# A change to a kernel

A Trainium2 kernel in raw Bass. Each change is traced through the code before it is run; then its result is given, and at the end why.

## The inputs

From the reference program:

~~~python
D_MODEL = 1024
BATCH = 1
SEQ = 256
DEPTH = 2
MEM_LEN = 256
EPS = 1e-6
Q_BLOCK = 128
A_HEADS = 8
A_QK_DIM = 64
A_V_DIM = 2 * A_QK_DIM
A_WIDTH = A_HEADS * A_V_DIM
B_WIDTH = D_MODEL // 2
CONV_W = 3
C_HEADS = 12
C_DIM = 128
C_WIDTH = C_HEADS * C_DIM
X_HEADS = 4
X_DIM = 128
X_WIDTH = X_HEADS * X_DIM
EVEN_MIX = A_WIDTH + B_WIDTH + X_WIDTH
ODD_MIX = C_WIDTH + X_WIDTH
EVEN_IN = 4 * A_WIDTH + 4 * B_WIDTH + 2 * X_WIDTH
ODD_IN = 4 * C_WIDTH + C_HEADS + 2 * X_WIDTH
DEPTH_2 = 1
GRID_W = 64
CTX_LEN = 256
HEAD_DIM = 64
ATTN_HEADS = 8
ATTN_KV_HEADS = 2
GQA_GROUP = ATTN_HEADS // ATTN_KV_HEADS
RET_HEADS = 8
ATTN_WIDTH = ATTN_HEADS * HEAD_DIM
KV_WIDTH = ATTN_KV_HEADS * HEAD_DIM
RET_WIDTH = RET_HEADS * HEAD_DIM
MIX_WIDTH = ATTN_WIDTH + RET_WIDTH
IN_PROJ_WIDTH = ATTN_WIDTH + 2 * KV_WIDTH + 4 * RET_WIDTH
FFN_HIDDEN = -(-8 * D_MODEL // (3 * 256)) * 256
N_MOD = 6
QBLOCK = 128
RET_CHUNK = 128
ROPE_BASE = 10000.0
ATTN_SCALE = HEAD_DIM ** -0.5
def setup_inputs(seed=0):
    out = dict(first_inputs(seed))
    for name, value in second_inputs(seed + 1).items():
        if name != "x":
            out[name + "_2"] = value
    return out
def setup_inputs(seed=0):
    import zlib
    import numpy as np
    out = dict(_drawn_inputs(seed))
    spreads = {}
    factors = {'e_norm_g': 3.112,
     'e_a_q_norm_g': 8.0,
     'e_a_k_norm_g': 8.0,
     'e_a_out_norm_g': 7.789,
     'e_b_conv_b': 8.0,
     'e_x_q_norm_g': 8.0,
     'e_x_k_norm_g': 8.0,
     'e_mem_norm_g': 8.0,
     'o_norm_g': 8.0,
     'o_c_q_norm_g': 8.0,
     'o_c_k_norm_g': 8.0,
     'o_x_q_norm_g': 8.0,
     'o_x_k_norm_g': 8.0,
     'o_mem_norm_g': 8.0,
     'g_post_mix_2': 200.0,
     'g_pre_ffn_2': 86.31,
     'g_post_ffn_2': 190.879,
     'q_norm_g_2': 64.0,
     'k_norm_g_2': 64.0,
     'ctx_2': 3.382,
     'c_ctx_2': 3.86,
     'b_mod_2': 8.0,
     'g_pre_mix_2': 8.0,
     'ret_decay_fwd_2': 8.0,
     'ret_decay_bwd_2': 8.0}
    for name, (base, spread) in spreads.items():
        noise = np.random.default_rng([zlib.crc32(name.encode()), seed]).standard_normal(out[name].shape)
        drawn = base * np.exp(spread * noise) if base else spread * noise
        out[name] = __import__('jax').numpy.asarray(drawn.astype(out[name].dtype))
    for name, factor in factors.items():
        out[name] = (out[name] * factor).astype(out[name].dtype)
    return out
~~~

## The kernel

This version passes the check below. Parts that the changes do not touch are left out, as marked.

~~~python
import math
from contextlib import ExitStack
import numpy as np
import concourse.bass as bass
from concourse import mybir
F32 = mybir.dt.float32
F32R = mybir.dt.float32r
ACT = mybir.ActivationFunctionType
ALU = mybir.AluOpType
AX = mybir.AxisListType
P = 128
D = 1024
T = 256
NT = T // P
KT = D // P
CW = 512
SUBK = 2
PAIRK, PW = 4, 256
RAWK = 2
RAW_SLOTS, SPLIT_SLOTS, LEAD = 6, 4, 3
# ... lines 21 to 23 left out
EVEN_Y, ODD_Y, MIX_Y = 2048, 2048, 1024
# ... lines 25 to 41 left out
    at, out = 0, []
# ... lines 43 to 46 left out
    first = np.concatenate(out, axis=1)
# ... lines 48 to 57 left out
    return first, ret, np.ascontiguousarray(np.concatenate([cc, ss], axis=1))
class Step:
    def __init__(self, kind, panel=None, sub=None, h=None, src=None, dst=None, waits=(), xn=None, ready=None,
                 key=None, scale=None, bias=None, half=None, tile=None, gs=None, c=None, h_evac=None, gate=None,
                 gate_tile=None, tiles=None, prev_s=None, part=None, what=None, after=0, rows=0, chunk=None,
                 u=None, ctx=None, prev=None, mod_read=None, bias_done=None, which=None, mod_sb=None,
                 v_evac=None, g=None, rope_done=None, qfb=None, prev_o=None, qkT_sb=None, m_ready=None,
                 am_ready=None, ret_sb=None, gate_ready=None, first=None, sq_ready=None, both=False, summed=None, q=0):
        self.kind, self.on, self.free = kind, {}, {}
        self.panel, self.sub, self.h, self.src, self.dst, self.waits = panel, sub, h, src, dst, waits
        self.xn, self.ready, self.key, self.scale, self.bias, self.half = xn, ready, key, scale, bias, half
        self.tile, self.gs, self.c, self.h_evac, self.gate = tile, gs, c, h_evac, gate
        self.gate_tile, self.tiles, self.prev_s, self.part = gate_tile, tiles, prev_s, part
        self.what, self.after, self.rows, self.chunk, self.u, self.ctx = what, after, rows, chunk, u, ctx
        self.prev, self.mod_read, self.bias_done, self.which, self.mod_sb = prev, mod_read, bias_done, which, mod_sb
        self.v_evac, self.g, self.rope_done, self.qfb, self.prev_o = v_evac, g, rope_done, qfb, prev_o
        self.qkT_sb, self.m_ready, self.am_ready, self.ret_sb = qkT_sb, m_ready, am_ready, ret_sb
        self.gate_ready, self.first, self.sq_ready = gate_ready, first, sq_ready
        self.both, self.summed, self.q = both, summed, q
class Panel:
    def __init__(self, w, col, ncols, src, orient, kts):
        self.w, self.col, self.ncols, self.src, self.orient, self.kts = w, col, ncols, src, orient, kts
class Sub:
# ... lines 81 to 87 stand in the diff
class Head:
    def __init__(self, type, g, j, tile, ready, gain=None, rows=None, part=0, base=0, kT_sb=None):
        self.type, self.g, self.j, self.tile, self.ready = type, g, j, tile, ready
        self.gain, self.rows, self.part, self.base, self.kT_sb = gain, rows, part, base, kT_sb
# ... lines 92 to 94 left out
class Plan:
    def __init__(self):
        self.steps = []
        self.count = {}
        self.subs = []
        self.busy = {}
        self.acc_uses = 0
        self.src = {}
        self.tile_ready = {}
# ... lines 104 to 110 stand in the diff
        self.summed = {}
        self.gated = {}
        self.chunks = []
        self.pending = {}
        self.put_off = []
    def tick(self, st, *names):
        for n in names:
            self.count[n] = self.count.get(n, 0) + 1
            st.on[n] = self.count[n]
        if "ms_ready" in names and st.kind != "pv":
            st.ms_before, self.stat_ms = self.stat_ms, st.on["ms_ready"]
    def step(self, kind, **kw):
        st = Step(kind, **kw)
        self.steps.append(st)
        return st
    def uses(self, st, bank, by):
        st.free[bank] = self.busy.get(bank)
        self.busy[bank] = (by, st.on[by])
    def next_acc(self, st, by):
        st.acc = self.acc_uses % 2
# ... lines 131 to 133 left out
    def panel(self, w, col, ncols, src, evac, orient="tok", kts=KT, opened=False, order=None, put_off=False, heads_first=False, **kw):
        pan = Panel(w, col, ncols, src, orient, kts)
        pan.heads_first = heads_first
        ev = Step("evac_" + evac, panel=pan, **kw)
        ticks = {"norm": ("sq_ready", "ms_ready", "rstd_ready", "qk_evac"), "copy": ("v_evac",),
                 "gate": ("tanh_ready", "gate_ready"), "conv_h": ("v_evac",), "conv_c": ("conv_u",),
                 "conv_b": ("v_evac",), "conv_z": ("tanh_ready", "gate_ready"),
                 "resid": ("resid_done", "resid_done", "sq_ready", "sq_ready"), "forget": ("forget_sb",),
                 "rope": ("rope_done",), "normrope": ("sq_ready", "ms_ready", "rstd_ready", "norm_mid", "rope_done"),
                 "ctxkv": ("sq_ready", "ms_ready", "rstd_ready", "norm_mid", "v_evac", "rope_done"),
                 "latkv": ("sq_ready", "ms_ready", "rstd_ready", "norm_mid", "v_evac", "rope_done"),
                 "mix": ("sq_ready", "sq_ready", "v_evac", "v_evac"), "end": (), "ffa": ("ff_lo", "ff_sum", "tanh_ready", "gate_ready"), "ffb": ("ff_lo", "ff_sum", "ytmp_ready", "yhi_ready", "y_ready")}
        frees = {"norm": "qk_evac", "copy": "v_evac", "gate": "gate_ready", "conv_h": "v_evac", "conv_c": "conv_u",
                 "conv_b": "v_evac", "conv_z": "gate_ready", "resid": "resid_done", "forget": "forget_sb",
                 "rope": "rope_done", "normrope": "norm_mid", "ctxkv": "v_evac", "latkv": "v_evac",
                 "mix": "v_evac", "end": None, "ffa": "ff_sum", "ffb": "ff_sum"}
        pan.ev, pan.ticks, pan.frees = ev, ticks[evac], frees[evac]
        pan.acc = self.acc_uses % 2
        pan.free_acc = self.busy.get(("acc", pan.acc))
        self.acc_uses += 1
        pan.done = 0
        pan.put_off = put_off
        if not opened:
            for a, b in order or [(0, kts)]:
                self.parts(pan, a, b)
        return ev
    def parts(self, pan, first, end):
        subk = PAIRK if pan.orient == "pair" else SUBK
        for k0 in range(first, end, subk):
            nk = min(subk, end - k0)
            first = pan.done == 0
            pan.done += nk
            waits = []
            if first:
                waits += [pan.free_acc] if pan.free_acc else []
            if pan.src in self.src:
                turned, per = self.src[pan.src]
# ... lines 171 to 173 left out
            sub = Sub(len(self.subs), pan, k0, nk, first, pan.done == pan.kts, waits)
# ... lines 175 to 180 left out
                self.steps.append(Step("sub", sub=sub, tile=0))
                self.amid.pop(self.pos)()
                self.steps.append(Step("sub", sub=sub, tile=1))
# ... lines 184 to 187 left out
            if sub.last:
                ev = pan.ev
# ... lines 190 to 214 left out
    def at(self, pos, make, rank=0):
        self.later.setdefault(max(pos, self.pos), []).append((rank, len(self.steps), make))
    def run_due(self, pos):
        for _, _, make in sorted(self.later.pop(pos, []), key=lambda x: x[0]):
# ... lines 219 to 223 left out
        st = self.step("rows_norm", src=src, dst=dst, waits=waits, both=both, summed=summed)
# ... lines 225 to 232 left out
    def transposed(self, norm, key, scale, bias=None, pos=None, banks=("s0", "s1", "tp", "o")):
# ... lines 234 to 256 left out
    def transposed_by_k(self, xn, ready, key, scale, bias, pull=()):
        banks = ("s0", "s1", "tp", "o")
        self.fresh = 2
        st = self.step("rows_T0", xn=xn, ready=ready[0])
        for b in banks:
            st.free[b] = self.busy.get(b)
        turned = []
# ... lines 264 to 281 left out
    def group_last(self, n):
        *ahead, last = self.subs[-n:]
        for x in ahead:
            x.pair = "first"
        last.pair = ahead
        for x in self.subs[-n:]:
            if n > 2:
                x.hold = ahead[0].i + LEAD
# ... lines 290 to 329 stand in the diff
        if not st.apart:
            self.steps.append(st)
        for x in ends:
            self.tick(st, "sq_ready", "v_evac")
            self.busy[("acc", x.acc)] = ("v_evac", st.on["v_evac"])
# ... lines 335 to 342 stand in the diff
        st = self.step("mix_add", part=rows.part, first=rows)
        st.halves = halves
        self.tick(st, *["post_done"] * halves)
        return st
    def row_stat(self, part, src, *waits):
        st = self.step("row_stat", part=part, src=src, waits=waits)
        self.tick(st, *["sq_ready"] * len(waits), "ms_ready", "rstd_ready")
        self.uses(st, "scr", "sq_ready")
        return st
    def row_scale(self, stat, dst, dve=(0,), act=(1,)):
        st = self.step("row_scale", part=stat.part, first=stat, dst=dst)
        st.dve, st.act = dve, act
        done = {}
        for halves, name in ((dve, "rows_ready"), (act, "rows_act")):
# ... lines 357 to 364 left out
        kind = h.type
# ... lines 366 to 381 left out
        def f3(part=0):
# ... lines 383 to 408 left out
        def due(at, make, rank=0):
# ... lines 410 to 418 left out
    def grouped(self, pos, q, lat):
# ... lines 420 to 450 left out
        def beside(n):
            if 0 <= n - 2 < 6:
                transposes(units[n - 2], 1)
            if n < 8:
                units[n].pt = {}
                st = units[n]
                before = {b: self.busy.get(b) for b in ("s0", "s1")}
                scores(st)
                st.scores.free = before
            if self.put_off:
                self.steps.append(self.put_off.pop(0))
            if 0 <= n - 2:
                output(units[n - 2])
            ahead = n in (1, 7)
            if n < 8 and not ahead:
                exps(units[n])
            if 0 <= n - 1 < 8:
                transposes(units[n - 1], 0)
            if ahead:
                exps(units[n])
            if n < 8:
                norm(units[n])
# ... lines 473 to 477 left out
        def make(half):
            st = self.step("g_q", half=half, ready=[("rope_done", q.on["rope_done"])])
            self.tick(st, "gq_ps", "gq_sb")
            self.uses(st, ("tp", "o")[half], "gq_sb")
# ... lines 482 to 485 left out
    def load(self, what, after=0, rows=0):
        st = self.step("load", what=what, after=after, rows=rows)
# ... lines 488 to 497 left out
        done = []
# ... lines 499 to 509 left out
        last = pos + (KT - 1) * stride
# ... lines 511 to 532 left out
def make_plan(stop=None):
    pl = Plan()
    def heads(kind, g, evs, base, n, tile0, gap=4, **kw):
# ... lines 536 to 541 left out
    first = pl.row_scale(stat, "g0", dve=(0, 1), act=())
# ... lines 543 to 549 left out
    W = "e_w_in"
# ... lines 551 to 579 left out
    ev = pl.panel(W, 5632, CW, "x", "conv_z", "col", tile=8)
    st = pl.step("conv", gate=ev.on["gate_ready"])
    pl.tick(st, "ytmp_ready", "yhi_ready", "y_ready")
    for k in range(8, 12):
        pl.tile_ready[k] = st.on["y_ready"]
    outs = [pl.panel("e_w_out", c * CW, CW, "y", "resid", kts=EVEN_Y // P, c=c, order=[(0, 8), (12, 16), (8, 12)])
            for c in range(2)]
# ... lines 587 to 591 left out
    st = pl.norm_rows("h", "gates", both=True, summed=outs)
# ... lines 593 to 595 left out
    pl.tile_ready = {}
    W = "o_w_in"
    pl.panel(W, 6144, 12, "x", "forget", "row")
    def forget_turn():
        st = pl.step("forget_turn")
# ... lines 601 to 605 left out
        st = pl.step("forget_sum")
# ... lines 607 to 617 left out
        st = pl.norm_rows("g2", "g2", ("loaded_ctx", 16))
# ... lines 619 to 645 left out
    outs = [pl.panel("o_w_out", c * CW, CW, "y", "resid", kts=ODD_Y // P, c=c, opened=True) for c in range(2)]
# ... lines 647 to 657 left out
    st = pl.norm_rows("h", "gates", both=True, summed=[o.panel.ev for o in outs])
# ... lines 659 to 664 left out
    pl.tile_ready = {}
    q = pl.panel(V, 0, CW, "x", "normrope")
    pl.panel(V, 1792, CW, "side", "copy", dst=("g2", 1))
    v_evac = pl.count["v_evac"]
    def ctx_state():
        st = pl.step("ctx_state", v_evac=v_evac)
# ... lines 671 to 686 left out
        st = pl.step("gqa_kT", ready=[("rope_done", lat.on["rope_done"])])
# ... lines 688 to 697 left out
    outs = [pl.panel("w_out_2", c * CW, CW, "y", "end", kts=MIX_Y // P, c=c, which=0, mod_sb=pl.count["gate_sb"],
# ... lines 699 to 705 left out
    for o in outs:
        pl.parts(o.panel, 6, 8)
    assert set(pl.chunks) == set(range(10))
    pl.tile_ready = {}
    pl.group_last(3)
    rows, add, stat, scaled = {}, {}, {}, {}
# ... lines 712 to 752 stand in the diff
    for c in range(2):
        outs.append(pl.panel("w_ffn_out", c * CW, CW, "y", ("mix", "end")[c], kts=FFN // P, c=c, which=1, mod_sb=4))
    pl.group_last(2)
    for t in range(NT):
        pl.mix_add(pl.mix_rows(outs[1:], t, 1, 4))
    pl.step("store")
    return finish(pl)
def retention(pl, rq, pos):
    turned, queries, scores, out = {}, {}, {}, {}
    def ret_q():
        st = pl.step("ret_q", rope_done=pl.count["rope_done"])
# ... lines 764 to 769 left out
    def beside(n):
        if 0 < n < 4:
            turn(n)
        if n > 0:
            o = out[n - 1] = pl.step("ret_pv", h=n - 1, am_ready=scores[n - 1].on["am_ready"],
                                     qkT_sb=queries[n - 1].on["qkT_sb"], v_evac=rq[2].on["v_evac"])
            pl.tick(o, "o_ps", "ret_cols")
            pl.uses(o, "o", "ret_cols")
        if n < 4:
            a = queries[n] = pl.step("ret_T2", h=n, prev_o=pl.count["o_ps"], qfb=queries["ready"])
            pl.tick(a, "qkT_ps", "qkT_sb")
            pl.uses(a, "tp", "qkT_sb")
            s = scores[n] = pl.step("ret_scores", h=n, prev_o=pl.count["o_ps"], qkT_sb=turned[n].on["qkT_sb"])
            pl.tick(s, "s_ps", "am_ready")
            pl.uses(s, "s0", "am_ready")
            pl.uses(s, "s1", "am_ready")
        if 0 < n < 4:
            back(n - 1)
    def back(n):
        st = pl.step("ret_back", h=n, first=out[n])
# ... lines 790 to 792 left out
        st = pl.step("ret_norm", half=half, ret_sb=pl.count["ret_sb"])
# ... lines 794 to 796 left out
        st = pl.step("ret_out", half=half, gate_ready=pl.gated[4])
# ... lines 798 to 816 left out
    for st in steps:
# ... lines 818 to 821 left out
        for n, kind, x in held:
# ... lines 823 to 854 left out
    for st in pl.steps:
        if st.kind == "sub":
            upto = st.sub.i + LEAD - (st.sub.pair not in (None, "first") or st.tile == 0)
# ... lines 858 to 867 left out
    for st in out:
# ... lines 869 to 883 left out
    pl.steps, pl.raws = out, raws
# ... lines 885 to 895 left out
def program(nc, w, out, stop=None):
    first_c, ret_c, rope_c = constants()
    pl = make_plan(stop)
    ctx = ExitStack()
    with ctx:
# ... lines 901 to 908 left out
        whi = sb("whi", [P, SPLIT_SLOTS, SUBK, CW], F32R)
        wlo = sb("wlo", [P, SPLIT_SLOTS, SUBK, CW], F32R)
        xx = sb("xx", [P, KT, 2, T], F32R)
        xhi, xlo = xx[:, :, 0, :], xx[:, :, 1, :]
# ... lines 913 to 924 left out
        gates = sb("gates", [P, 16, T])
# ... lines 926 to 972 left out
        gflat = gates[:, :, :].rearrange("p k t -> p (k t)")
# ... lines 974 to 978 left out
        gpT = gflat[:, 3072:4096].rearrange("p (k t) -> p k t", t=P)
        kfb = gflat[:, 2048:4096].rearrange("p (t h f d) -> p t h f d", t=NT, h=8, f=2)
        qfb = g2[:, 0:2048].rearrange("p (t h f d) -> p t h f d", t=NT, h=8, f=2)
        ropes = {n: g2[:, 2048 + 256 * i:2304 + 256 * i].rearrange("p (c t d) -> p c t d", c=2, t=NT)
                 for i, n in enumerate(("ret", "q", "k"))}
        growb = g2[:, 2816:2944]
        kT2 = ptb
# ... lines 986 to 992 stand in the diff
        mixed = g0[:, 0:2048].rearrange("p (t d) -> p t d", t=NT)
        post_gain = (g0[:, 2048:3072], g1[:, 0:1024])
        gate_bias = (g2[:, 0:1024], g1[:, 1024:2048])
        acc = ctx.enter_context(nc.psum_tensor("acc", [P, 4, CW], F32))
        spsum = ctx.enter_context(nc.psum_tensor("spsum", [P, 2, CW], F32))
        tp = ctx.enter_context(nc.psum_tensor("tp", [P, CW], F32))
        opsum = ctx.enter_context(nc.psum_tensor("opsum", [P, CW], F32))
        S = {n: ctx.enter_context(nc.semaphore(n)) for n in SEMS}
        def acc2(a, n=CW):
            return acc[:, 2 * a:2 * a + 2, 0:n]
        def acct(a, n=4):
            return acc[:, 2 * a:2 * a + 2, :].rearrange("p b (c t) -> p (b c) t", t=T)[:, 0:n, :]
        def bank_of(name):
            b = {"s0": spsum[:, 0, :], "s1": spsum[:, 1, :], "tp": tp[:, :], "o": opsum[:, :]}[name]
            return b.rearrange("p (k t) -> p k t", t=T)
# ... lines 1008 to 1013 left out
        def slab(buf, slot, k0, nk, n):
            if nk == PAIRK:
                return buf[:, slot, :, :].rearrange("p k n -> p (k n)").rearrange("p (k n) -> p k n", n=PW)
            return buf[:, slot, k0:k0 + nk, 0:n]
        def y_part(k0, n, lo, p0=0, p1=P):
# ... lines 1019 to 1031 left out
        def _(sp):
# ... lines 1033 to 1047 left out
            for t in range(NT):
                sp.wait_ge(S[name], pl.count[name] - (t == 0 and name == "post_done"))
# ... lines 1050 to 1054 left out
        def _(pe):
            mm, tr = nc.tensor.matmul, nc.tensor.transpose
            def wait(pair):
                if pair:
                    pe.wait_ge(S[pair[0]], pair[1])
            def tok_tile(s, t, ks=range(SUBK)):
                pan, slot = s.panel, s.i % SPLIT_SLOTS
                o = acc[:, 2 * pan.acc + t, 0:pan.ncols]
                for k in ks:
                    hi, lo = operand(pan.src, s.k0 + k)
                    a, z = s.first and k == 0, s.last and k == s.nk - 1
                    hi, lo = hi[:, t * P:(t + 1) * P], lo[:, t * P:(t + 1) * P]
                    mm(o, hi, whi[:, slot, k, 0:pan.ncols], start=a, stop=False)
                    mm(o, hi, wlo[:, slot, k, 0:pan.ncols], start=False, stop=False)
                    last = mm(o, lo, whi[:, slot, k, 0:pan.ncols], start=False, stop=z)
                return last
            def col_tile(s, c, k):
                pan, slot = s.panel, s.i % SPLIT_SLOTS
                o = acct(pan.acc)[:, c, :]
                hi, lo = operand(pan.src, s.k0 + k)
                a, z = s.first and k == 0 and c % 2 == 0, s.last and k == s.nk - 1
                wh, wl = (t[:, slot, k, c * P:(c + 1) * P] for t in (whi, wlo))
# ... lines 1077 to 1105 stand in the diff
                    if s.last:
                        last.then_inc(S["t0_done"], 1)
                    return
                if s.pair:
                    last = tok_tile(s, 0)
                    if s.last:
                        last.then_inc(S["t0_done"], 1)
                    for x in s.pair:
                        tok_tile(x, 1).then_inc(S["sub_done"], 1)
                    last = tok_tile(s, 1)
                elif pan.orient == "tok" and s.by_k:
                    for k in range(s.nk):
                        wait(s.by_k[k])
# ... lines 1119 to 1123 left out
                elif pan.orient == "row":
                    for k in range(s.nk):
                        hi, lo = operand(pan.src, s.k0 + k)
                        o, a, z = acc[0:pan.ncols, 2 * pan.acc, 0:T], s.first and k == 0, s.last and k == s.nk - 1
                        wh, wl = (x[:, slot, k, 0:pan.ncols] for x in (whi, wlo))
# ... lines 1129 to 1131 left out
                elif pan.orient == "pair":
                    for k in range(s.nk):
                        wait(s.by_k[k] if s.by_k else None)
                        kk, a, z = s.k0 + k, s.first and k == 0, s.last and k == s.nk - 1
                        for c in range(PW // P):
                            o = acc[:, 2 * pan.acc + c, :]
                            wh, wl = (slab(x, slot, 0, PAIRK, PW)[:, k, c * P:(c + 1) * P] for x in (whi, wlo))
# ... lines 1139 to 1144 left out
                last.then_inc(S["sub_done"], 1)
            def setup(st):
                pe.wait_ge(S["loaded_rows"], 16 * 3)
                tr(acc[:, 0, 0:P], rows1, ident)
                mm(acc[:, 0, P:P + 9], rows2, ident[0:9, 0:9], is_transpose=True).then_inc(S["cols_ps"], 1)
            def rows_T(st):
                wait(st.free[st.bank])
                for pair in st.ready:
                    wait(pair)
                bank = bank_of(st.bank)
                for k in range(2):
                    for t in range(NT):
                        kk = 2 * st.q + k
                        last = tr(bank[:, k, t * P:(t + 1) * P],
                                  rows_of[st.xn][:, t, kk * P:(kk + 1) * P], ident)
                last.then_inc(S["rt_ps"], 1)
            def rows_T0(st):
                for b in ("s0", "s1", "tp", "o"):
                    wait(st.free[b])
                for k in range(KT):
                    if k % 4 == 0:
                        wait(st.ready[k // 4])
                    tr(bank_of(("s0", "s1", "tp", "o")[k % 4])[:, k // 4, 0:P], rows_of[st.xn][:, 0, k * P:(k + 1) * P], ident)
            def rows_turn(st):
                wait(st.free.get(st.bank))
                ts = slice(st.part * P, (st.part + 1) * P)
                for i in range(2):
# ... lines 1172 to 1178 stand in the diff
                    wait(st.ready[i])
                    last = tr(bank_of(st.bank)[:, i, P:T], rows_of[st.xn][:, 1, k * P:(k + 1) * P], ident)
                last.then_inc(S["rt_ps"], 1)
            def qkT_(st):
# ... lines 1183 to 1192 left out
            def scores(st):
# ... lines 1194 to 1197 left out
                if h.type in "AC":
                    for half in range(2 if h.type == "A" else 1):
                        p0, p1 = (half * 64, half * 64 + 64) if h.type == "A" else (0, P)
                        bank = spsum[:, half if h.type == "A" else h.n % 2, :]
# ... lines 1202 to 1251 left out
            def mod_turn(st):
# ... lines 1253 to 1255 left out
                rows = mix_row if st.which == "mix" else ffn_row
# ... lines 1257 to 1360 left out
            def ret_pv(st):
# ... lines 1362 to 1371 left out
                for e in (0, 1):
                    last = mm(opsum[e * 64:e * 64 + 64, 0:T], sfb[:, 2 * st.h + e, :], qfbT[:, e, :], start=False, stop=True,
                              skip_group_check=True)
# ... lines 1375 to 1380 left out
            def ret_out(st):
                pe.wait_ge(S["rn_ready"], st.on["rn_ready"])
                wait(st.free["tp"])
                for k in range(2):
                    for t in range(NT):
                        kk = 2 * st.half + k
# ... lines 1387 to 1397 left out
        def _(act):
# ... lines 1399 to 1404 left out
            def wait(pair):
                if pair and pair[1] > 0:
                    act.wait_ge(S[pair[0]], pair[1])
            def link(ins):
                chain[0] += 1
                ins.then_inc(S["act_chain"], 1)
                act.wait_ge(S["act_chain"], chain[0])
# ... lines 1412 to 1424 left out
            def split(st):
# ... lines 1426 to 1430 left out
                nc.scalar.copy(slab(whi, s.i % SPLIT_SLOTS, 0, s.nk, n),
                               slab(raw, s.raw.i % RAW_SLOTS, s.koff, s.nk, n)).then_inc(S["hi_ready"], 1)
            def rows_norm(st):
                if st.summed is None:
                    before_squares(st)
                    for t in range(NT):
                        for name, value in st.waits:
                            if name != f"loaded_x{1 - t}":
                                wait((name, value - (name == "post_done" and t == 0)))
                        ins = f(scr[:, :], rows_of[st.src][:, t, :], ACT.Square, accum_out=stat(st, 0)[:, t:t + 1])
                        if t == 0:
                            link(ins)
                    ins.then_inc(S["sq_ready"], 1)
# ... lines 1444 to 1448 left out
            def rows_T(st):
                hi = (xhi if st.key == "x" else shi)[:, 2 * st.q:2 * st.q + 2, :]
                wait(("rt_ps", st.on["rt_ps"]))
                a = scale_cols(st.scale)
                if st.bias is None:
                    for k in range(2):
                        kk = 2 * st.q + k
# ... lines 1456 to 1461 left out
                for dst in (hi, tmp):
                    if dst is tmp:
                        wait(st.free["scr"] if st.q == 0 else ("rt_lo", st.on["rt_lo"] - 2))
                    for k in range(2):
                        kk = 2 * st.q + k
                        last = f(dst[:, k, :], bank_of(st.bank)[:, k, :], ACT.Identity, scale=a[:, kk:kk + 1],
                                 bias=b[:, kk:kk + 1])
                last.then_inc(S["rt_hi"], 1)
            def rows_Tk(st):
# ... lines 1471 to 1473 left out
                wait(("rt_ps", st.on["rt_ps"]))
                if st.bias is None:
                    if k >= 4:
                        wait(("rt_lo", st.on["rt_lo"] - 4))
                    f(hi, x, ACT.Copy, scale=a).then_inc(S["rt_hi"], 1)
                    return
                b = scale_cols(st.bias)[:, k:k + 1]
                wait(("mcol_done", st.ready_cols))
                f(hi, x, ACT.Identity, scale=a, bias=b)
                if k == 0:
                    wait(st.free["scr"])
                elif k >= 4:
# ... lines 1486 to 1499 stand in the diff
            def mix_squares(st):
                squares(st.first)
            def mix_rows(st):
                if not st.apart:
# ... lines 1504 to 1509 stand in the diff
                    else:
                        act.wait_ge(S["sub_done"], x.done)
                        wait(("sq_ready", st.on["sq_ready"] - len(st.summed)))
                    f(scr[:, x.c * CW:(x.c + 1) * CW], acc2(x.acc)[:, st.part, :], ACT.Square,
                      accum_out=mixsq[:, x.c, st.part:st.part + 1]).then_inc(S["sq_ready"], 1)
            def row_stat(st):
                wait(st.free["scr"])
                n = len(st.waits)
                for i, pair in enumerate(st.waits):
                    wait(pair)
                    c = slice(i * D // n, (i + 1) * D // n)
                    f(scr[:, c], rows_of[st.src][:, st.part, c], ACT.Square, accum_out=stat(st, 0)[:, i:i + 1])\
                        .then_inc(S["sq_ready"], 1)
            def row_scale(st):
                for c in st.act:
                    wait(("rstd_ready", st.first.on["rstd_ready"]))
                    src, dst = (rows_of[x][:, st.part, c * CW:(c + 1) * CW] for x in (st.first.src, st.dst))
                    f(dst, src, ACT.Copy, scale=stat(st.first, 2)[:, 0:1]).then_inc(S["rows_act"], 1)
# ... lines 1528 to 1535 left out
            def evac_norm(st):
                act.wait_ge(S["sub_done"], st.done)
                before_squares(st)
                f(scr[:, :].rearrange("p (t n) -> p t n", t=NT), acc2(st.acc), ACT.Square).then_inc(S["sq_ready"], 1)
            def evac_copy(st):
                act.wait_ge(S["sub_done"], st.done)
                if st.dst == ("g2", 2):
                    wait(("cum_out", 16))
                if st.dst == ("g2", 0):
                    wait(("gate_sb", 2))
                nc.scalar.copy(grp(*st.dst).rearrange("p (t n) -> p t n", t=NT), acc2(st.acc)).then_inc(S["v_evac"], 1)
            def evac_gate(st):
                act.wait_ge(S["sub_done"], st.done)
                n = st.panel.ncols // P
                f(gates[:, st.tile:st.tile + n, :], acct(st.acc, n), ACT.Tanh, scale=0.5).then_inc(S["tanh_ready"], 1)
            def evac_conv_h(st):
                act.wait_ge(S["sub_done"], st.done)
                nc.scalar.copy(g2[:, 0:1024].rearrange("p (c t) -> p c t", t=T), acct(st.acc)).then_inc(S["v_evac"], 1)
            def evac_conv_b(st):
                act.wait_ge(S["sub_done"], st.done)
                nc.scalar.copy(g2[:, 1024:2048].rearrange("p (c t) -> p c t", t=T), acct(st.acc))\
                    .then_inc(S["v_evac"], 1)
# ... lines 1558 to 1596 left out
            def pv(st):
                h = st.h
                if h.type == "A":
                    wait(("on_ready", st.on["on_ready"] - 1))
                    wait(("o_ps", st.on["o_ps"]))
                    for t in range(NT):
                        at = slice(t * P, (t + 1) * P)
                        ins = f(pv_sq[:, at], opsum[:, at], ACT.Square, accum_out=stat(st, 0)[:, t:t + 1])
# ... lines 1605 to 1733 left out
        def _(dve):
            tt, ts, stt = nc.vector.tensor_tensor, nc.vector.tensor_scalar, nc.vector.scalar_tensor_tensor
            chain = [0]
            def wait(pair):
                if pair and pair[1] > 0:
                    dve.wait_ge(S[pair[0]], pair[1])
            def link(ins):
                chain[0] += 1
                ins.then_inc(S["dve_chain"], 1)
                dve.wait_ge(S["dve_chain"], chain[0])
# ... lines 1744 to 2130 left out
            def ret_norm(st):
# ... lines 2132 to 2138 left out
                tt(r, r, each(mu), ALU.subtract).then_inc(S["ret_mid"], 1)
# ... lines 2140 to 2143 left out
            def ret_out(st):
                wait(("rt_ps", st.on["rt_ps"]))
# ... lines 2146 to 2151 left out
                tt(ylo[:, k:k + 2, :], z, yhi[:, k:k + 2, :].bitcast(F32), ALU.subtract).then_inc(S["y_ready"], 1)
            def evac_mix(st):
                dve.wait_ge(S["sub_done"], st.done)
                wait(("gate_sb", st.mod_sb))
                c = slice(st.c * CW, (st.c + 1) * CW)
                tt(mixed[:, 1, c], acc2(st.acc)[:, 1, :], post_gain[st.which][:, c], ALU.mult).then_inc(S["v_evac"], 1)
                wait(("sq_ready", st.on["sq_ready"] - 1))
                tt(mixed[:, 0, c], acc2(st.acc)[:, 0, :], post_gain[st.which][:, c], ALU.mult).then_inc(S["v_evac"], 1)
            def mix_rows(st):
                t, n = st.part, len(st.summed)
                wait(("gate_sb", st.mod_sb))
                for i, x in enumerate(st.summed):
                    wait(("sq_ready", st.on["sq_ready"] - (n - 1 - i)))
                    if x.c == 0 or n == 1:
                        link(ts(stat(st, 0)[:, 0:1], mixsq[:, 0, t:t + 1], 1.0 / D, EPS, ALU.mult, ALU.add))
# ... lines 2167 to 2174 stand in the diff
                wait(("v_evac", x.on["v_evac"]))
                for i in range(st.halves):
                    c = slice(i * D // st.halves, (i + 1) * D // st.halves)
                    stt(h_res[:, t, c], mixed[:, t, c], stat(x, 2)[:, 0:1], h_res[:, t, c], ALU.mult, ALU.add)\
                        .then_inc(S["post_done"], 1)
            def row_stat(st):
                if len(st.waits) == 1:
                    wait(("sq_ready", st.on["sq_ready"]))
                    mean(st, 1, D)
                    return
                wait(("sq_ready", st.on["sq_ready"] - 1))
                link(ts(stat(st, 1)[:, 1:2], stat(st, 0)[:, 0:1], 1.0 / D, EPS, ALU.mult, ALU.add))
                wait(("sq_ready", st.on["sq_ready"]))
# ... lines 2188 to 2199 stand in the diff
                    src, dst = (rows_of[x][:, st.part, c * CW:(c + 1) * CW] for x in (st.first.src, st.dst))
                    ts(dst, src, stat(st.first, 2)[:, 0:1], None, ALU.mult).then_inc(S["rows_ready"], 1)
            def rows_Tk(st):
                hi, lo = ((xhi, xlo) if st.key == "x" else (shi, slo))
                wait(("rt_hi", st.on["rt_hi"]))
                if st.bias is None:
                    stt(lo[:, st.q, :], bank_of(st.bank)[:, st.q // 4, :], scale_cols(st.scale)[:, st.q:st.q + 1],
                        hi[:, st.q, :].bitcast(F32), ALU.mult, ALU.subtract).then_inc(S["rt_lo"], 1)
                    return
                tt(lo[:, st.q, :], scr[:, st.q % 4 * T:st.q % 4 * T + T], hi[:, st.q, :].bitcast(F32), ALU.subtract)\
                    .then_inc(S["rt_lo"], 1)
# ... lines 2211 to 2213 left out
            def ffa_sum(st):
                wait(("ff_lo", st.on["ff_lo"]))
                tt(gates[:, st.tile:st.tile + 2, :], acc2(st.acc)[:, :, 0:T], half_of(st), ALU.add).then_inc(S["ff_sum"], 1)
            def ffb_sum(st):
                z = half_of(st)
                wait(("ff_lo", st.on["ff_lo"]))
                tt(z, acc2(st.acc)[:, :, 0:T], z, ALU.add).then_inc(S["ff_sum"], 1)
                wait(("ff_sum", st.on["ff_sum"]))
                wait(("gate_ready", st.gate))
                stt(z, gates[:, st.gate_tile:st.gate_tile + 2, :], 0.5, z, ALU.mult, ALU.mult).then_inc(S["ytmp_ready"], 1)
# ... lines 2224 to 2241 left out
            does = {"setup": setup, "setup_gains": setup_gains, "split": split, "rows_norm": rows_norm,
                    "rows_T": rows_T, "evac_norm": evac_norm, "evac_gate": evac_gate, "evac_conv_z": evac_gate,
                    "evac_conv_c": evac_conv_c, "conv_taps": conv_taps, "late_half": late_half, "conv_mul": conv_mul, "conv": conv, "evac_resid": evac_resid,
                    "evac_forget": evac_forget, "forget_turn": forget_turn, "forget_log": forget_log, "forget_sum": forget_sum, "scores": scores, "pv": pv, "oT": oT,
                    "mod": mod, "gate_rows": gate_rows, "mod_cols": mod_cols,
                    "rope_tables": rope_tables, "evac_ctxkv": evac_kv, "evac_latkv": evac_kv,
                    "evac_rope": evac_rope, "evac_normrope": evac_normrope, "decays": decays,
# ... lines 2249 to 2255 stand in the diff
        @block.gpsimd
        def _(pool):
            def wait(pair):
                if pair and pair[1] > 0:
                    pool.wait_ge(S[pair[0]], pair[1])
            groups_of = {"rows_norm": NT, "evac_norm": 16, "evac_normrope": 16, "evac_ctxkv": 4, "evac_latkv": 4,
                         "pv": NT, "ret_norm": 8, "mix_rows": 1, "row_stat": 1}
# ... lines 2263 to 2282 left out
            def mod_row(st):
                st = st.first
                wait(("mod_sb", st.on["mod_sb"]))
# ... lines 2286 to 2296 left out
            def load(st):
                wait(("o_ps", st.after))
                wait(("rt_ps", st.rows))
# ... lines 2300 to 2367 left out
~~~

## The check

Each version is built for the chip and then run in the instruction-level simulator with its race detector on. The run must end, and the outputs must be finite and agree with the reference within bounds. A version can fail by a data race, a semaphore race, a deadlock, NaN or inf, wrong values, a read of memory that it has not written, or a refusal by the build. The simulator fills memory that was never written with NaN and refuses most reads of bytes that still belong to an earlier tile.

## Change 1, to the kernel above

~~~diff
--- before.py
+++ after.py
@@ -81,7 +81,7 @@
     def __init__(self, i, panel, k0, nk, first, last, waits):
         self.i, self.panel, self.k0, self.nk, self.waits = i, panel, k0, nk, waits
         self.first, self.last = first, last
-        self.pair, self.by_k, self.by_tile, self.hold = None, None, None, None
+        self.pair, self.by_k, self.hold = None, None, None
 class Load:
     def __init__(self, i, w, row, nk, col, ncols, read):
         self.i, self.w, self.row, self.nk, self.col, self.ncols, self.read = i, w, row, nk, col, ncols, read
@@ -104,7 +104,7 @@
         self.later = {}
         self.amid = {}
         self.fresh = 0
-        self.turned, self.taken = {}, {}
+        self.turned = {}
         self.pos = 0
         self.heads = 0
         self.stat_ms = 0
@@ -290,40 +290,22 @@
             if x.last:
                 self.tick(x.panel.ev, "t0_done")
     def turn_tile(self, t, xn, ready):
-        self.turned[t] = []
         for j, b in enumerate(("s0", "s1", "tp", "o")):
             st = self.step("rows_turn", xn=xn, ready=ready, part=t, q=j)
             if t == 0:
                 st.free[b] = self.busy.get(b)
-            self.tick(st, "rt_ps")
+            else:
+                self.tick(st, "rt_ps")
+                self.turned[j] = st
             st.bank = b
-            self.turned[t].append(st)
-    def take_tile(self, t, k, key, scale, bias, both):
-        turned = self.turned[t][k % 4]
-        st = self.step("rows_take", part=t, q=k, key=key, scale=scale, bias=bias, both=both)
+    def take(self, k, key, scale, bias, both):
+        st = self.step("rows_take", q=k, key=key, scale=scale, bias=bias, both=both)
+        turned = self.turned[k % 4]
         st.on["rt_ps"], st.bank = turned.on["rt_ps"], turned.bank
         self.tick(st, "rt_hi", "rt_lo")
         st.ready_cols = self.count["mcol_done"]
-        self.taken[t, k] = st.on["rt_lo"]
         self.busy[st.bank] = ("rt_lo", st.on["rt_lo"])
         self.src[key] = st.on["rt_lo"], KT
-    def by_tiles(self, make, between):
-        at = len(self.steps)
-        ev = make()
-        new = self.steps[at:]
-        del self.steps[at:]
-        assert new[-1] is ev and all(st.kind == "sub" for st in new[:-1])
-        subs = [st.sub for st in new[:-1]]
-        for x in subs:
-            x.waits = [pair for pair in x.waits if pair[0] != "rt_lo"]
-            x.hold = subs[-1].i + 2
-            self.steps.append(Step("sub", sub=x, tile=0))
-        between()
-        for x in subs:
-            x.by_tile = [[("rt_lo", self.taken[t, x.k0 + k]) for k in range(x.nk)] for t in range(NT)]
-            self.steps.append(Step("sub", sub=x, tile=1))
-        self.steps.append(ev)
-        return ev
     def mix_rows(self, ends, t, which, mod_sb, beside=None):
         st = Step("mix_rows", part=t, summed=ends, which=which, mod_sb=mod_sb)
         st.apart = beside is not None
@@ -335,8 +317,8 @@
         self.tick(st, "ms_ready", "rstd_ready")
         self.uses(st, "scr", "sq_ready")
         if st.apart:
-            self.step("mix_squares", first=st)
-            beside()
+            self.step("mix_first", first=st)
+            beside(lambda: self.step("mix_squares", first=st))
             self.steps.append(st)
         return st
     def mix_add(self, rows, halves=1):
@@ -712,41 +694,33 @@
     def row_stat(t):
         n = add[t].on["post_done"]
         stat[t] = pl.row_stat(t, "h", ("post_done", n - 1), ("post_done", n))
-    def take(t, k, both):
-        pl.take_tile(t, k, "x", "ffn_A", "ffn_B", both)
     def scale(t):
         scaled[t] = pl.row_scale(stat[t], "gates")
+    def first_tile(squares):
+        row_stat(0)
+        squares()
+        scale(0)
     rows[0] = pl.mix_rows(outs, 0, 0, pl.count["gate_sb"])
     add[0] = pl.mix_add(rows[0], halves=2)
+    rows[1] = pl.mix_rows(outs, 1, 0, pl.count["gate_sb"], beside=first_tile)
+    pl.turn_tile(0, "gates", scaled[0])
+    add[1] = pl.mix_add(rows[1], halves=2)
     pl.step("pull")
-    row_stat(0)
-    rows[1] = pl.mix_rows(outs, 1, 0, pl.count["gate_sb"], beside=lambda: scale(0))
-    pl.turn_tile(0, "gates", scaled[0])
-    take(0, 0, True)
-    take(0, 1, True)
-    add[1] = pl.mix_add(rows[1], halves=2)
-    take(0, 2, True)
-    take(0, 3, False)
     row_stat(1)
-    take(0, 4, True)
     scale(1)
-    take(0, 5, False)
-    take(0, 6, True)
-    take(0, 7, False)
-    pl.step("pull")
-    def second_tile():
-        pl.turn_tile(1, "gates", scaled[1])
-        for k in range(KT):
-            take(1, k, k % 2 == 0)
-        pl.step("pull")
+    pl.turn_tile(1, "gates", scaled[1])
+    pl.fresh = 2
+    for k in range(KT):
+        pl.take(k, "x", "ffn_A", "ffn_B", k % 2 == 0)
+        if k == 5:
+            pl.step("pull")
     pl.load("post_ffn", after=pl.count["o_ps"])
     m = pl.mod(pl.mod(pl.pos + 8, 10), 11)
     pl.gate_row(m + 3, 10)
     pl.gate_row(m + 6, 11)
     for j in range(0, FFN, PW):
         slot = j // PW % 4 * 2
-        first = lambda: pl.panel("w_ffn_in", j, PW, "x", "ffa", "pair", tile=slot)
-        a = pl.by_tiles(first, second_tile) if j == 0 else first()
+        a = pl.panel("w_ffn_in", j, PW, "x", "ffa", "pair", tile=slot)
         pl.panel("w_ffn_in", FFN + j, PW, "x", "ffb", "pair", gate_tile=slot, gate=a.on["gate_ready"],
                  tiles=list(range(j // P, (j + PW) // P)))
     outs = []
@@ -986,7 +960,7 @@
         sfb = pbuf[:, 0:512].rearrange("p (h d) -> p h d", h=8)
         qfbT = gflat[:, 2048:2560].rearrange("p (h t) -> p h t", h=2)
         am = gflat[:, 3072:4096].rearrange("p (s n) -> p s n", s=2)
-        shifted = gflat[:, 2048:3072].rearrange("p (k t) -> p k t", t=P)
+        shifted = gflat[:, 2048:4096].rearrange("p (k t) -> p k t", t=T)
         ret = g0[:, 0:1024].rearrange("p (t n) -> p t n", t=NT)
         lat_k, lat_v = (g0[:, 1024 + 256 * i:1280 + 256 * i].rearrange("p (t d) -> p t d", t=NT) for i in (0, 1))
         ctx_k, ctx_v = (g0[:, 1536 + 256 * i:1792 + 256 * i].rearrange("p (t d) -> p t d", t=NT) for i in (0, 1))
@@ -1077,29 +1051,17 @@
                 mm(o, wh, hi, start=a, stop=False, skip_group_check=True)
                 mm(o, wl, hi, start=False, stop=False, skip_group_check=True)
                 return mm(o, wh, lo, start=False, stop=z, skip_group_check=True)
-            def pair_tile(s, t):
-                pan, slot, ts = s.panel, s.i % SPLIT_SLOTS, slice(t * P, (t + 1) * P)
-                for k in range(s.nk):
-                    wait(s.by_tile[t][k])
-                    kk, a, z = s.k0 + k, s.first and k == 0 and t == 0, s.last and k == s.nk - 1 and t == 1
-                    for c in range(PW // P):
-                        o = acc[:, 2 * pan.acc + c, :].rearrange("p (a t) -> p a t", t=T)[:, :, ts]
-                        wh, wl = (slab(x, slot, 0, PAIRK, PW)[:, k, c * P:(c + 1) * P] for x in (whi, wlo))
-                        mm(o, wh, xx[:, kk, :, ts], start=a, stop=False, skip_group_check=True)
-                        last = mm(o[:, 0, :], wl, xx[:, kk, 0, ts], start=False, stop=z, skip_group_check=True)
-                return last
             def sub(st):
                 s, pan = st.sub, st.sub.panel
-                a_tile = pair_tile if pan.orient == "pair" else tok_tile
                 if st.tile == 1:
-                    a_tile(s, 1).then_inc(S["sub_done"], 1)
+                    tok_tile(s, 1).then_inc(S["sub_done"], 1)
                     return
                 for pair in s.waits:
                     wait(pair)
                 pe.wait_ge(S["lo_ready"], s.i + 1)
                 slot = s.i % SPLIT_SLOTS
                 if st.tile == 0:
-                    a_tile(s, 0)
+                    tok_tile(s, 0)
                     return
                 if s.pair == "first":
                     last = tok_tile(s, 0)
@@ -1172,7 +1134,8 @@
                     k = st.q + 4 * i
                     wait(st.ready[i])
                     last = tr(bank_of(st.bank)[:, i, ts], rows_of[st.xn][:, st.part, k * P:(k + 1) * P], ident)
-                last.then_inc(S["rt_ps"], 1)
+                if st.part == 1:
+                    last.then_inc(S["rt_ps"], 1)
             def rows_T1(st):
                 for i in range(2):
                     k = st.q + 4 * i
@@ -1486,14 +1449,14 @@
                     wait(("rt_lo", st.on["rt_lo"] - 4))
                 f(scr[:, k % 4 * T:k % 4 * T + T], x, ACT.Identity, scale=a, bias=b).then_inc(S["rt_hi"], 1)
             def rows_take(st):
-                k, ts = st.q, slice(st.part * P, (st.part + 1) * P)
+                k = st.q
                 a, b = (scale_cols(x)[:, k:k + 1] for x in (st.scale, st.bias))
-                x = bank_of(st.bank)[:, k // 4, ts]
+                x = bank_of(st.bank)[:, k // 4, :]
                 wait(("rt_ps", st.on["rt_ps"]))
                 wait(("mcol_done", st.ready_cols))
                 if k >= 4:
                     wait(("rt_lo", st.on["rt_lo"] - 4))
-                ins = f(xhi[:, k, ts], x, ACT.Identity, scale=a, bias=b)
+                ins = f(xhi[:, k, :], x, ACT.Identity, scale=a, bias=b)
                 if st.both:
                     ins = f(shifted[:, k, :], x, ACT.Identity, scale=a, bias=b)
                 ins.then_inc(S["rt_hi"], 1)
@@ -1504,6 +1467,8 @@
                     squares(st)
             def squares(st):
                 for i, x in enumerate(st.summed):
+                    if st.apart and i == 0:
+                        wait(("v_evac", st.on["v_evac"] - 1))
                     if st.part == 0:
                         wait(("t0_done", x.on["t0_done"]))
                         wait(st.free["scr"])
@@ -2167,8 +2132,16 @@
                     if x.c == 1:
                         stt(stat(st, 1)[:, 0:1], mixsq[:, 1, t:t + 1], 1.0 / D, stat(st, 0)[:, 0:1], ALU.mult, ALU.add)\
                             .then_inc(S["ms_ready"], 1)
-                    c = slice(x.c * CW, (x.c + 1) * CW)
-                    tt(mixed[:, t, c], acc2(x.acc)[:, t, :], post_gain[st.which][:, c], ALU.mult).then_inc(S["v_evac"], 1)
+                    if not (st.apart and i == 0):
+                        mix_product(st, x)
+            def mix_product(st, x):
+                t, c = st.part, slice(x.c * CW, (x.c + 1) * CW)
+                tt(mixed[:, t, c], acc2(x.acc)[:, t, :], post_gain[st.which][:, c], ALU.mult).then_inc(S["v_evac"], 1)
+            def mix_first(st):
+                st = st.first
+                wait(("gate_sb", st.mod_sb))
+                dve.wait_ge(S["sub_done"], st.summed[0].done)
+                mix_product(st, st.summed[0])
             def mix_add(st):
                 t, x = st.part, st.first
                 wait(("rstd_ready", x.on["rstd_ready"]))
@@ -2188,12 +2161,12 @@
                 stt(stat(st, 1)[:, 0:1], stat(st, 0)[:, 1:2], 1.0 / D, stat(st, 1)[:, 1:2], ALU.mult, ALU.add)\
                     .then_inc(S["ms_ready"], 1)
             def rows_take(st):
-                k, t = st.q, slice(st.part * P, (st.part + 1) * P)
+                k = st.q
                 wait(("rt_hi", st.on["rt_hi"]))
                 if not st.both:
                     a, b = (scale_cols(x)[:, k:k + 1] for x in (st.scale, st.bias))
-                    link(ts(shifted[:, k, :], bank_of(st.bank)[:, k // 4, t], a, b, ALU.mult, ALU.add))
-                tt(xlo[:, k, t], shifted[:, k, :], xhi[:, k, t].bitcast(F32), ALU.subtract).then_inc(S["rt_lo"], 1)
+                    link(ts(shifted[:, k, :], bank_of(st.bank)[:, k // 4, :], a, b, ALU.mult, ALU.add))
+                tt(xlo[:, k, :], shifted[:, k, :], xhi[:, k, :].bitcast(F32), ALU.subtract).then_inc(S["rt_lo"], 1)
             def row_scale(st):
                 for c in st.dve:
                     wait(("rstd_ready", st.first.on["rstd_ready"]))
@@ -2249,7 +2222,7 @@
                     "g_scores": g_scores, "g_norm": g_norm, "g_pv": g_pv,
                     "kfb": kfb_, "ret_q": ret_q, "ret_arg": ret_arg, "ret_two": ret_two, "ret_scores": ret_scores,
                     "ret_norm": ret_norm, "ret_out": ret_out, "evac_mix": evac_mix, "late_two": late_two, "late_three": late_three,
-                    "mix_rows": mix_rows, "mix_add": mix_add, "row_stat": row_stat, "row_scale": row_scale, "rows_Tk": rows_Tk, "rows_take": rows_take}
+                    "mix_rows": mix_rows, "mix_add": mix_add, "row_stat": row_stat, "row_scale": row_scale, "rows_Tk": rows_Tk, "rows_take": rows_take, "mix_first": mix_first}
             for st in pl.steps:
                 if st.kind in does:
                     does[st.kind](st)
~~~

### Trace

1. Hunks in order.
- `Sub`: drops `by_tile`.
- `Plan.__init__`: drops `taken`.
- `turn_tile`: ticks `rt_ps` and fills `turned` only for t == 1. `take` replaces `take_tile`; `by_tiles` goes.
- `mix_rows` (plan): emits `mix_first`, then calls `beside` with a closure that emits `mix_squares`. Touches `sq_ready`, `v_evac`, `ms_ready`, `rstd_ready` and `scr` bookkeeping.
- `make_plan`: `row_stat(0)` moves into `first_tile`, the `beside` of `rows[1]`. The takes come after both turns.
- `shifted`: from gflat 2048:3072 to 2048:4096, 256 per k.
- PE: `pair_tile` goes; `rows_turn` increments `rt_ps` for part 1 only.
- ACT: `rows_take` covers both tiles; `squares` gains a `v_evac` wait.
- DVE: `mix_product` and `mix_first` are new; `rows_take` is full width; the dispatch table gains `mix_first`.

2. Bounds of `shifted`. `gates` is [P, 16, 256], so gflat has 4096 columns. The new view has 2048 columns, 8 × 256, ending at 4096: in bounds. Does `gpT` or `am` (3072:4096) still have a reader? Both feed the mix whose output panel has finished before `rt_ps`, because PE issues those matmuls before the turns and MATMULs complete in program order. The printed `ffa` writes use tiles 0 to 7, columns 0:2048, outside `shifted`. No fault here.

3. `rt_ps`. Four turns of part 0 give no increment; four turns of part 1 give four. Plan ticks match: four. `take(0)` uses `turned[0].on`, `take(4)` the same step, so k = 0..7 waits on base+1..base+4, cycling. PE completes in order, so part 0's transposes precede each increment. Part 1's lack of a `free` entry is covered by part 0's wait earlier on the same queue.

4. PSUM sharing in `rows_take`. For k = 1 (`both` False) ACT reads bank s1 for `xhi`, then DVE waits `rt_hi` and reads s1 through `ts`. Could ACT at k = 5 read s1 meanwhile? ACT waits `rt_lo` at `on - 4`, which is k = 1's own tick, given after DVE's read. For k = 7 the wait is on k = 3's. The Trainium skill's PSUM page makes two engines on one bank and quadrant an error even when both read; this wait prevents it. The DVE `ts` to `tt` dependency goes through `link`. Operands are legal: fp32 PSUM to SBUF.

5. Plan bookkeeping for the mix block. Let S be `sq_ready`, M be `ms_ready`, R be `rstd_ready` and V be `v_evac` before `rows[0]`. `rows[0]` has two ends: `sq_ready` S+1, S+2; `v_evac` V+1, V+2; `ms_ready` M+1; `rstd_ready` R+1; `busy["scr"]` = (`sq_ready`, S+2). `add[0]` ticks `post_done` twice.

Now `rows[1]`. The ticks run before `if st.apart`: `sq_ready` goes to S+4, `v_evac` to V+4, `ms_ready` M+2, `rstd_ready` R+2. Then `self.uses(st, "scr", "sq_ready")` sets `busy["scr"]` to S+4. Only then does `beside` run and call `row_stat(0)`, which ticks `sq_ready` to S+5, S+6, `ms_ready` M+3, `rstd_ready` R+3, and whose `uses` stores `st.free["scr"]` = (`sq_ready`, S+4).

6. Emission order: `mix_rows(0)`, `mix_add(0)`, `mix_first`, `row_stat(0)`, `mix_squares`, `row_scale(0)`, `mix_rows(1)`. The question is whether those numbers fit that order. They are handed out as rows[1] then row_stat, but the steps run as row_stat then mix_squares.

7. ACT by hand. `mix_rows(0)` squares bring `sq_ready` to S+2. For `mix_rows(1)` the `if not st.apart` branch leaves the squares to `mix_squares`. The next relevant ACT step is `row_stat(0)`, whose first line is `wait(st.free["scr"])`, so ACT waits for `sq_ready` ≥ S+4. Increments S+3 and S+4 come on ACT itself, physically from this step's own two Square activations, and S+5, S+6 from `mix_squares` after it. Could another engine raise it? The printed `sq_ready` increments of this phase are ACT's `.then_inc(S["sq_ready"], 1)` in `squares` and `row_stat`; DVE here only waits on it. The value stays S+2, and ACT blocks on its own later instruction.

8. Did the old order have this? There `row_stat(0)` was called before `mix_rows(..., beside=lambda: scale(0))`, so its free value was S+2, its ticks S+3, S+4, and `mix_squares` took S+5, S+6; `scale` ticks none of the statistic semaphores. Plan order and issue order agreed. The move breaks exactly that.

9. DVE independently. `mix_first` needs `gate_sb` and `sub_done` and raises `v_evac` to V+3; the new wait in `squares` is `on - 1` = V+3, satisfiable. Then `row_stat(0)` waits `sq_ready` ≥ S+5, which ACT never reaches. Even if ACT passed, `row_scale(0)` waits `rstd_ready` ≥ R+3, while only the statistics of `mix_rows(0)` and `row_stat(0)` have been issued: at most R+2. The third needs `mix_rows(1)`'s `ms_ready`, which sits behind that wait on DVE. A second cycle, then.

10. Could the left-out part of `finish` reorder these steps? Its visible lines handle held and `sub` steps; the rest is not printed. Nothing shown moves `mix_squares` ahead of `row_stat`, and `mix_rows(1)` would also have to precede `row_scale(0)`.

11. Remaining places. `add[1]` follows `rows[1]` with `post_done` ticks in order. `row_stat(1)` and `scale(1)` are in call order, so consistent. `by_tile` has no printed user left; `sub` with tile 0 or 1 now goes to `tok_tile`, and pair panels reach the `orient == "pair"` branch. `mix_first` is registered for DVE only, which is its one engine.

12. Weighing. The full-width takes, the bank alternation and `shifted` hold up. The statistic bookkeeping does not: ACT waits for `sq_ready` S+4 with S+2 reached and its own increments behind the wait. This holds on every schedule and comes before any wrong value could be stored. The forecast is a deadlock at `row_stat(0)`.

Verdict before the run: it deadlocks (chance of passing: 4 in 100).

### Result

The version deadlocked.

~~~text
DeadlockException: Deadlock detected!
simulate(): machine quiescent with 13 timeline(s) still parked — deadlock:
  Core 0: ACT waits for an instruction of its own.
  Core 0: ACT is stuck at I-8465 (EventSemaphore, just before kernel.py:1486): sq_ready (Sem126) is 41 and must be >= 43. ACT I-8466 (Activation, kernel.py:1486) would add 1, but comes 1 instruction after this wait, on the same engine; 9 more instructions would add to it.
  Core 0: PL is stuck at I-11252 (TensorTensor, kernel.py:2241): ms_ready (Sem127) is 34 and must be >= 36. DVE I-10723 (TensorScalarPtr, kernel.py:2161) would add 1, but comes 2 instructions after I-10720, where DVE is stuck; 4 more instructions would add to it.
  Core 0: PE is stuck at I-5650 (Matmult, kernel.py:1136): rows_ready (Sem129) is 10 and must be >= 11. DVE I-10725 (TensorScalarPtr, kernel.py:2174) would add 1, but comes 3 instructio
~~~

## Trying a fix

Step 7 found it: ACT's sq_ready 41 against 43 is its S+2 against S+4. PL's ms_ready 34 against 36 fits step 9's second cycle. The repair is to number `rows[1]` after `beside`, in issue order; doing so inside `mix_rows` keeps the new order of work.

~~~diff
--- before.py
+++ after.py
@@ -310,6 +310,8 @@
         st = Step("mix_rows", part=t, summed=ends, which=which, mod_sb=mod_sb)
         st.apart = beside is not None
-        if not st.apart:
-            self.steps.append(st)
+        if st.apart:
+            self.step("mix_first", first=st)
+            beside(lambda: self.step("mix_squares", first=st))
+        self.steps.append(st)
         for x in ends:
             self.tick(st, "sq_ready", "v_evac")
@@ -317,8 +319,4 @@
         self.tick(st, "ms_ready", "rstd_ready")
         self.uses(st, "scr", "sq_ready")
-        if st.apart:
-            self.step("mix_first", first=st)
-            beside(lambda: self.step("mix_squares", first=st))
-            self.steps.append(st)
         return st
     def mix_add(self, rows, halves=1):
~~~

`row_stat(0)` now waits for S+2 and owns S+3, S+4, M+2 and R+2; `mix_rows(1)` owns S+5, S+6, M+3 and R+3. `mix_first` still gives V+3, which `squares` awaits, and the closure reads its step's counts only at emission. Both cycles close. The hidden risk is the left-out placing of pulls and the `fresh` waits, or an unseen user of the widened `shifted`; these look smaller than the evidence for the repair. Chance of passing: 84 in 100.

The patched version passed the check.

The pass confirms that `row_stat(0)` and `rows[1]` can finish with counts given out in issue order; the patched version was not run on a chip. The patch cures the fault. It adds no wait, keeps the order of the steps and gives up no part of the change. The pass also met the forecast's worry about the pulls, `fresh` and `shifted`. The other printed `mix_rows` calls pass no `beside`, so no further place needs mending.

## Why change 1 failed

The rule is the code's own. A `then_inc` adds to a shared counter, so the numbers that `tick` gives out must follow the order in which the increments are issued. Before the change `row_stat(0)` was planned before `mix_rows` ticked for `rows[1]`, and the callback held only `scale(0)`, which ticks none of the statistic semaphores. A chip would hang too: ScalarE is strict FIFO by the Trainium skill's PSUM page, and the code has ACT wait on its own later increments.

The trace in hindsight. Steps 5 to 7 decided it, and the message bears out their numbering. In step 9 the DVE wait for `rstd_ready` ≥ R+3 was not reached in the run, but the Pool line shows the same misnumbering in `ms_ready`. The patched version gives `row_stat(0)` R+2, so it lacks that cycle. Step 10 left open whether the unprinted part of `finish` reorders these steps, and the message settles it: ACT stands in front of its own increment. The full-width takes and `shifted` of steps 2 to 4 were not reached in the failing run. The patched version keeps them, and its pass clears them in the simulator only.

To carry over. When a plan step moves into a callback, compare the order in which counter values and buffer-free records are handed out with the order in which each engine issues the increments. A wait whose value counts increments placed later on the same in-order queue, and that nothing else can supply, never ends.
